# A change to a kernel

A Trainium2 kernel in raw Bass. Each change is traced through the code before it is run; then its result is given, and at the end why.

## The inputs

From the reference program:

~~~python
D_MODEL = 1024
BATCH = 1
SEQ = 256
DEPTH = 2
EPS = 1e-6
PLE_DIM = 256
N_BRANCHES = 4
CONV_CH = 512
CONV_K = 31
SSM_HEADS = 8
SSM_HEAD_DIM = 64
SSM_INNER = SSM_HEADS * SSM_HEAD_DIM
SSM_GROUPS = 2
SSM_STATE = 64
SSM_CONV = 5
SSM_CONV_CH = SSM_INNER + 2 * SSM_GROUPS * SSM_STATE
SSM_CHUNK = 128
ATT_PATTERNS = ((128, 1), (512, 4), (2048, 16))
ATT_GROUPS = len(ATT_PATTERNS)
ATT_HEADS = 8
ATT_HEAD_DIM = 64
ATT_WIDTH = ATT_HEADS * ATT_HEAD_DIM
REL_BUCKETS = 32
REL_MAX_DIST = 1024
FNET_GROUPS = 4
FNET_GROUP_DIM = 128
FNET_WIDTH = FNET_GROUPS * FNET_GROUP_DIM
FFN_DIM = 2816
N_EXPERTS = 8
TOP_K = 2
EXPERT_DIM = 3584
ATT_IN_COLS = 3 * ATT_GROUPS * ATT_WIDTH
CONV_IN_COLS = 2 * CONV_CH
SSM_IN_COLS = SSM_INNER + SSM_CONV_CH + 2 * SSM_HEADS
FNET_IN_COLS = FNET_WIDTH
OFF_CONV = ATT_IN_COLS
OFF_SSM = OFF_CONV + CONV_IN_COLS
OFF_FNET = OFF_SSM + SSM_IN_COLS
IN_COLS = OFF_FNET + FNET_IN_COLS
kernel_name = 'hybrid_parallel_mixer_encoder'
~~~

The reference program's inputs, by name, type and shape:

~~~text
x: float32 [1, 256, 1024]
p: float32 [2, 1, 256, 256]
rel_bias: float32 [32, 24]
norm_mix: float32 [2, 1024]
w_in: float32 [2, 1024, 7440]
conv_dw: float32 [2, 31, 512]
conv_dw_b: float32 [2, 512]
conv_ln_g: float32 [2, 512]
conv_ln_b: float32 [2, 512]
conv_out: float32 [2, 512, 1024]
ssm_conv_w: float32 [2, 5, 768]
ssm_conv_b: float32 [2, 768]
ssm_a_log: float32 [2, 2, 8]
ssm_dt_bias: float32 [2, 2, 8]
ssm_d: float32 [2, 8]
ssm_norm: float32 [2, 512]
ssm_out: float32 [2, 512, 1024]
attn_out: float32 [2, 512, 1024]
fnet_out: float32 [2, 512, 1024]
w_gate: float32 [2, 4, 1024, 1024]
b_gate: float32 [2, 4, 1024]
w_out: float32 [2, 1024, 1024]
norm_ffn: float32 [2, 1024]
ffn_w1: float32 [1, 1024, 2816]
ffn_w3: float32 [1, 1024, 2816]
ffn_w2: float32 [1, 2816, 1024]
moe_router: float32 [1, 1024, 8]
moe_w1: float32 [1, 8, 1024, 3584]
moe_w3: float32 [1, 8, 1024, 3584]
moe_w2: float32 [1, 8, 3584, 1024]
ple_gate: float32 [2, 1024, 1024]
ple_proj: float32 [2, 256, 1024]
final_norm: float32 [1024]
~~~

## The kernel

This version passes the check below. Parts that the changes do not touch are left out, as marked.

~~~python
from contextlib import ExitStack
import math
import numpy as np
import concourse.bass as bass
from concourse import mybir
F32 = mybir.dt.float32
F32R = mybir.dt.float32r
I32 = mybir.dt.int32
U32 = mybir.dt.uint32
ACT = mybir.ActivationFunctionType
ALU = mybir.AluOpType
AX_X = mybir.AxisListType.X
P = 128
# ... lines 14 to 20 left out
SSM_HEADS, SSM_HEAD_DIM, SSM_GROUPS, SSM_STATE, SSM_CONV = 8, 64, 2, 64, 5
SSM_INNER = SSM_HEADS * SSM_HEAD_DIM
SSM_CONV_CH = SSM_INNER + 2 * SSM_GROUPS * SSM_STATE
# ... lines 24 to 43 left out
BLK = 2048
RING = 6
# ... lines 46 to 59 left out
UNIT = BLK // 2
SLOTS = 6
# ... lines 62 to 71 left out
           ("ssm_d", SSM_HEADS), ("a_log", DT), ("dt_bias", DT),
           ("w_dt", KT * DT), ("router", KT * N_EXPERTS),
           ("p", PLE_DIM // P * SEQ))
AT = {}
PK = 0
for _name, _n in _PARAMS:
    AT[_name] = PK
    PK += _n
_CONSTS = (("ident", P), ("upto", P), ("from", P), ("before", P), ("ones", P), ("slots", P),
           ("dft_ch", 2 * P), ("dft_cos", TT * SEQ), ("dft_sin", TT * SEQ), ("experts", N_EXPERTS),
           ("gains", (2 * DEPTH + 1) * KT))
CAT = {}
CK = 0
for _name, _n in _CONSTS:
    CAT[_name] = CK
    CK += _n
FNET, CONV, SSM, ATT = range(4)
BRANCH_OF = (3, 1, 2, 0)
N_PROJ = 59
DTC = 20
SSM_HC = 3
SSM_YC = 6
RC_EXP, RC_MASK = 15, 14
T_XBC, T_Z, T_DT, T_FN, T_V = 8, 14, 18, 19, 23
T_Q = T_V + 12
HB = N_BRANCHES // 2
LATE_BLOCKS = HB * BRANCH_BLOCKS + 4
EARLY_BLOCKS = 17
# ... lines 100 to 106 stand in the diff
AK = SEQ + 2 * P
BK = TT * SEQ + 2 * P
DUALS = HP * TT
HEAD_ROWS = ATT_GROUPS * 2 * SEQ
def trunk_program(nc, x, wm, wd, we, wp, pk_in, cst_in, onehot, relb, out):
    ctx = ExitStack()
    with ctx:
        def sb(name, shape, dt=F32):
            return ctx.enter_context(nc.sbuf_tensor(name, shape, dt))
        def sem(name):
            return ctx.enter_context(nc.semaphore(name))
        scratch = nc.dram_tensor("bias_rows", [ATT_HEADS, ATT_GROUPS, 2 * SEQ], F32)
        with nc.sbuf_tensor("ring", [P, RING, BLK], F32) as ring:
# ... lines 120 to 131 stand in the diff
        gt = sb("gt", [P, 2, SEQ])
        with nc.sbuf_tensor("gate_high_c", [P, UNIT], F32R) as ghc:
            pass
        xbcp = sb("xbcp", [P, XT, SEQ + 2 * SPAD])
        with nc.sbuf_tensor("gate_high_b", [P, UNIT], F32R) as ghb:
            pass
        glu = sb("glu", [P, CT, SEQ + 2 * PAD])
        topi = sb("topi", [P, TT, 8], U32)
        cnt = sb("cnt", [P, 4])
        passes_sb = sb("passes", [P, 1], I32)
        rstd = sb("rstd", [P, SEQ])
        rms_t = sb("rms_t", [P, 2, SEQ])
        half_b = sb("half_b_gate", [P, N_BRANCHES * KT])
        mixers = ExitStack()
        def msb(name, shape, dt=F32):
            return mixers.enter_context(nc.sbuf_tensor(name, shape, dt))
        glu_a = msb("glu_a", [P, 2, 2, SEQ])
        glu_s = msb("glu_s", [P, 2, 2, SEQ])
        qk = msb("qk", [P, 2 * ATT_GROUPS, HP, SEQ])
        cvfa = msb("cvfa", [P, 2 * CT * SEQ])
        v = msb("v", [P, TT, ATT_GROUPS * ATT_WIDTH])
        ex = msb("ex", [P, 2, 6, P])
        mm_ = msb("mm", [P, 2, 6, P])
        sc = msb("sc", [P, SSM_GROUPS, 6, P])
        dts = msb("dts", [P, 8, TT * DT])
        dt_ = msb("dt", [P, TT, DT])
        dta = msb("dta", [P, TT, DT])
# ... lines 159 to 165 left out
        with nc.sbuf_tensor("mix_high", [P, KT, SEQ], F32R) as mhi:
            pass
# ... lines 168 to 189 left out
        gha = sb("gate_high_a", [P, 2, UNIT], F32R)
        whi = sb("whi", [P, SLOTS, UNIT], F32R)
        wlo = sb("wlo", [P, SLOTS, UNIT], F32R)
# ... lines 193 to 213 left out
        ps = ctx.enter_context(nc.psum_tensor("ps", [P, 8 * 512], F32))
        def bank(b, lo=0, n=512):
# ... lines 216 to 237 left out
        s_pj = sem("proj_tile_ready")
        s_pf = sem("proj_tile_copied")
# ... lines 240 to 270 left out
        s_ybs = sem("ssm_branch_ready")
# ... lines 272 to 287 left out
        s_bm = sem("mix_tile_ready")
# ... lines 289 to 332 left out
        s_phh = sem("ple_input_hi")
        s_phl = sem("ple_input_lo")
        s_pl = sem("ple_tile_ready")
        s_pg = sem("ple_gate_ready")
        s_pt = sem("ple_term_ready")
        s_out = sem("out_written")
        s_step = sem("pool_step")
        def wait_block(eng, r, j):
            eng.wait_ge(s_loaded[j % RING], (r + (j // RING + 1)) * 16)
        def load_block(eng, j, src, used=None):
            if used is not None:
                eng.wait_ge(*used)
            eng.dma_start(ring[:, j % RING, :], src).then_inc(s_loaded[j % RING], 16)
        def skip_block(eng, j, used):
            if used is not None:
                eng.wait_ge(*used)
            eng.sem_inc(s_loaded[j % RING], 16)
        def mixer_used(l, j):
            if j < PROJ_BLOCKS:
                return s_pj, l * N_PROJ + (2 * j + 2 + (1 if j >= 9 else 0))
            if j < MIX_BLOCKS - LATE_BLOCKS:
                b, k = divmod(j - PROJ_BLOCKS, BRANCH_BLOCKS)
                return s_br, l * (N_BRANCHES * KT) + (b * KT + (2, 4, 4, 6, 8, 8)[k])
            return s_tl, l * LATE_UNITS + 2 * (j - (MIX_BLOCKS - LATE_BLOCKS) + 1)
        def split_used(block):
            return s_wl, 2 * block + (2 - 2 * RING)
        def ple_used(l, j):
            return (s_pp, l + 1) if j == PLE_BLOCKS - 1 else (s_ul, l * PLE_UNITS + 2 * j + 2)
# ... lines 361 to 367 stand in the diff
            return 2 * j + 2 + (1 if j >= 9 else 0)
        def tile_w(j, half):
            return [ring[:, j % RING, k * COLS + half * P:k * COLS + half * P + P] for k in range(KT)]
        block = ctx.enter_context(nc.Block())
        @block.sync
        def _(sp):
            sp.dma_start(h[:, :, :], x).then_inc(s_x, 16)
            sp.dma_start(onehot_sb, onehot).then_inc(s_relL, 16)
            sp.dma_start(cst[:, :], cst_in).then_inc(s_cst, 16)
            sp.dma_start(pk[:, :], pk_in[0]).then_inc(s_pk, 16)
            def load_ple(l, used):
                for j in range(PLE_BLOCKS):
                    load_block(sp, j, wp[l, j], used(j))
                for j in range(PLE_BLOCKS, RING):
                    skip_block(sp, j, used(j))
            for l in range(DEPTH):
                for j in range(MIX_BLOCKS):
                    if j < RING:
                        used = ple_used(l - 1, j) if l and j < PLE_BLOCKS else None
                    else:
                        used = mixer_used(l, j - RING)
                    load_block(sp, j, wm[l, j], used)
                for j in range(MIX_BLOCKS, MIX_ROUNDS * RING):
                    skip_block(sp, j, mixer_used(l, j - RING))
                def first_used(j):
                    at = MIX_ROUNDS * RING - RING + j
                    return mixer_used(l, at) if at < MIX_BLOCKS else None
                if l < 1:
# ... lines 396 to 433 left out
        def _(pe):
# ... lines 435 to 444 left out
            def project(l):
                base = l * N_PROJ
                def room(t):
                    if t >= 4:
                        pe.wait_ge(s_pf, base + (t - 3))
# ... lines 450 to 453 left out
                def first_block():
                    for k in range(KT):
                        if k % 4 == 0:
                            pe.wait_ge(s_ed, l * (2 * EARLY_BLOCKS) + (k // 4 + 1))
                        if k % 2 == 0:
                            pe.wait_ge(s_eil, l * 4 + (k // 2 + 1))
                        for half in range(2):
                            m = three(bank(half, 0, SEQ), weights(0, k, half * P, P), (xhi[:, k, :], xlo[:, k, :]),
                                      k == 0, k == KT - 1)
                            if k == KT - 1:
                                m.then_inc(s_pj, 1)
                def product(dst, j, operands, first):
                    for k in range(KT):
                        if first and k % 4 == 0:
                            pe.wait_ge(s_ed, l * (2 * EARLY_BLOCKS) + (2 * j + k // 4 + 1))
                        m = three(dst, *operands(k), k == 0, k == KT - 1)
                    m.then_inc(s_pj, 1)
# ... lines 471 to 496 left out
                m.then_inc(s_pj, 1)
# ... lines 498 to 505 left out
                assert t == T_Q
# ... lines 507 to 513 left out
            def query_key(l, t):
                j = EARLY_BLOCKS + t // 2
                if t < 2:
                    pe.wait_ge(s_xtc, l * TT + (t + 1))
                elif t < 4:
                    pe.wait_ge(s_sc, l * 2 + (t - 1))
                else:
                    pe.wait_ge(s_pf, l * N_PROJ + (T_Q + t - 3))
# ... lines 522 to 529 left out
                m.then_inc(s_pj, 1)
            def fnet(l):
                cumsum_rows(l)
                pe.wait_ge(s_pf, l * N_PROJ + T_Q)
# ... lines 534 to 563 left out
            def ssm_prep(l):
                pe.wait_ge(s_f2c, l * FNET_GROUPS + FNET_GROUPS)
                pe.wait_ge(s_crc, l + 1)
                for g in range(SSM_GROUPS):
# ... lines 568 to 586 left out
            def cumsums(l, hh):
                for g in range(SSM_GROUPS):
                    for part in range(4):
                        d, tt = divmod(part, TT)
                        at = hh + d * SSM_HEADS + g * 4
# ... lines 592 to 594 left out
            def head_y(l, hh):
                for g in range(SSM_GROUPS):
                    pe.wait_ge(s_mm, l * SSM_HEADS + (2 * hh + g + 1))
                    for tt, parts in enumerate((((0, 0), (5, 1)), ((4, 0), (1, 1)))):
                        lo = hh * 64 + g * 256
# ... lines 600 to 602 left out
            def query_key_heads(l):
                cumsums(l, 0)
                for hh in range(SSM_HEADS // SSM_GROUPS):
                    for t in range(5):
                        query_key(l, 5 * hh + t)
                        if hh >= 2 and t == 2:
                            conv_norm(l, hh - 2)
                    head_y(l, hh)
                    if hh < SSM_HEADS // SSM_GROUPS - 1:
                        cumsums(l, hh + 1)
                for t in range(20, 24):
                    query_key(l, t)
            def ssm_out(l):
                pe.wait_ge(s_pf, l * N_PROJ + (T_Q + 22))
# ... lines 617 to 631 left out
                chain(bank(6 + m_ % 2, 0, SEQ),
                      [ring[:, out_j % RING, c * 512 + col:c * 512 + col + P] for c in range(CT)],
                      [ybr[:, b * CT + c, :] for c in range(CT)])
                for k in range(KT):
                    if k % 4 == 0 and m_ % 2 == 0:
                        pe.wait_ge(s_gl, l * (2 * HB * 4) + (b * KT + m_ + k // 4 + 1))
                    at = k * COLS + m_ % 2 * P
                    hi = k % 4 * COLS + m_ % 2 * P
                    m = three(bank(6 + m_ % 2, SEQ, SEQ),
                              (gate_slot(m_ // 2, k // 4)[:, hi:hi + P], ring_lo[:, j % RING, at:at + P]),
                              (xhi[:, k, :], xlo[:, k, :]), k == 0, k == KT - 1)
                m.then_inc(s_br, 1)
            def scores(l, d):
                i, tt = divmod(d, TT)
                if d:
                    pe.wait_ge(s_sb, l * UNITS + 2 * d)
                for g in range(ATT_GROUPS):
                    at, n = (0, SEQ) if g == 0 else (SEQ + (g - 1) * P, P)
                    key = 0 if g == 0 else (1 - tt) * P
                    for u in range(2):
                        m = pe.matmul(bank(4 + u, at, n),
                                      qk[64 * u:64 * u + 64, g, i, tt * P:tt * P + P],
                                      qk[64 * u:64 * u + 64, ATT_GROUPS + g, i, key:key + n], start=True, stop=True)
                m.then_inc(s_s, 1)
            def transposes(l, d):
                for u in range(2):
                    n = l * UNITS + 2 * d + u
# ... lines 659 to 664 stand in the diff
            def values(l, d):
                i, tt = divmod(d, TT)
                for u in range(2):
                    n = l * UNITS + 2 * d + u
                    pe.wait_ge(s_tc, n + 1)
                    if d:
                        pe.wait_ge(s_oc, n - 1)
                    col = (2 * i + u) * ATT_HEAD_DIM
                    chain(bank(2 + u, 0, ATT_HEAD_DIM), [pt[:, u, b * P:b * P + P] for b in range(4)],
# ... lines 674 to 680 stand in the diff
                    transposes(l, d)
                    if d < DUALS - 1:
                        scores(l, d + 1)
                    branch_tile(l, d // 4, 2 * d % KT + 1)
                    values(l, d)
            def attention_out(l):
                pe.wait_ge(s_oc, l * UNITS + UNITS)
                for c in range(CT):
                    for tt in range(TT):
                        m = pe.transpose(bank(c // 2, (c % 2) * SEQ + tt * P, P), ao[:, tt, c * P:c * P + P],
                                         con("ident"))
                m.then_inc(s_ot, 1)
            def three(dst, lhs, rhs, first, last):
                pe.matmul(dst, lhs[0], rhs[0], start=first, stop=False, skip_group_check=True)
                pe.matmul(dst, lhs[0], rhs[1], start=False, stop=False, skip_group_check=True)
                return pe.matmul(dst, lhs[1], rhs[0], start=False, stop=last, skip_group_check=True)
            def both(hi, lo, *at):
                return hi[at], lo[at]
            def branches(l):
                for b in range(HB, N_BRANCHES):
                    units = l * LATE_UNITS + (b - HB) * BRANCH_UNITS
                    def gate(m_):
                        pe.wait_ge(s_bm, l * (N_BRANCHES * KT) + b * KT + (m_ - 1))
                        first = m_ // 4 * 6 + (m_ % 4 // 2) * 4
                        for u in range(2):
                            pe.wait_ge(s_tl, units + (first + u + 1))
                            for k in range(4 * u, 4 * u + 4):
# ... lines 708 to 757 left out
            def dense():
                def up(c, slot, units):
                    if c is not None:
                        pe.wait_ge(s_hm, c)
                    for u in range(4):
                        pe.wait_ge(s_wl, units + (u + 1))
                        for k in (2 * u, 2 * u + 1):
                            if slot == 0 and c is None and k % 2 == 0:
                                pe.wait_ge(s_xl, u + 1)
                            for t in range(4):
                                col = (k % 2) * 512 + t * P
                                m = three(bank(t, 0, SEQ), both(whi, wlo, slice(None), (slot + u) % SLOTS,
# ... lines 770 to 772 left out
                def down(c, slot, units, par_, first=False, last=False):
                    pe.wait_ge(s_hl, c + 1)
                    for half in range(2):
                        pe.wait_ge(s_wl, units + (half + 1))
                        for m_ in range(KT):
                            m = three(bank(4 + m_ // 2, (m_ % 2) * SEQ, SEQ),
                                      both(whi, wlo, slice(None), (slot + half) % SLOTS, slice(m_ * P, m_ * P + P)),
# ... lines 780 to 810 left out
            def experts(passes):
# ... lines 812 to 819 left out
                def up_unit(cc, u, slot, units):
                    pe.wait_ge(s_wl, units + (u + 1))
                    for k in (2 * u, 2 * u + 1):
                        col = (k % 2) * 512
                        m = three(bank(cc % 2), both(xhi, xlo, slice(None), k, slice(0, P)),
                                  both(whi, wlo, slice(None), (slot + u) % SLOTS, slice(col, col + 512)),
# ... lines 826 to 946 left out
        def _(act):
# ... lines 948 to 954 left out
            def early_high(l, j):
                if j < EARLY_BLOCKS:
                    if j >= 3:
                        act.wait_ge(s_pj, l * N_PROJ + proj_tiles(j - 3))
                    elif l:
                        act.wait_ge(s_pl, (l - 1) * KT + (2, KT, 6)[j])
                    act.wait_ge(s_loaded[j % RING], (l * LAYER0_ROUNDS + (j // RING + 1)) * 16)
                    for u in range(2):
                        act.activation(whi[:, (2 * j + u) % SLOTS, :], ring[:, j % RING, u * UNIT:u * UNIT + UNIT],
                                       ACT.Copy).then_inc(s_eh, 1)
            def project(l):
                base = l * N_PROJ
                def tile(t, dst, func=ACT.Copy, rows=(0, SEQ)):
                    act.wait_ge(s_pj, base + (t + 1))
                    act.activation(dst, bank(t % 4, *rows), func).then_inc(s_pf, 1)
# ... lines 970 to 995 left out
                    early_highs(2 * pair + 3)
                    for c in range(2):
                        tile(4 * pair + 2 + c, glu_s[:, pair, c, :], ACT.Sigmoid)
                    early_highs(2 * pair + 4)
                for c in range(XT):
                    tile(T_XBC + c, xbcp[:, c, SPAD:SPAD + SEQ])
                    if c % 2:
                        early_highs(7 + c // 2)
                act.wait_ge(s_relW, 16)
                for j in range(2):
                    for tt in range(TT):
                        tile(T_Z + 2 * j + tt, z[:, tt, j * COLS:(j + 1) * COLS], ACT.Silu)
                    early_highs(10 + j)
                tile(T_DT, dts[:, 0, :], rows=(0, TT * DT))
                for g in range(FNET_GROUPS):
                    tile(T_FN + g, fu[:, g, :])
                    if g % 2:
                        early_highs(12 + g // 2)
                for j in range(6):
                    if j == 0:
                        ssm(l)
                        dt_exps(l)
                    for tt in range(TT):
                        tile(T_V + 2 * j + tt, v[:, tt, j * COLS:(j + 1) * COLS])
                    early_highs(14 + j)
                    if j >= 4:
                        query_key_highs(l, EARLY_BLOCKS + j - 4)
# ... lines 1023 to 1030 stand in the diff
                for u in range(2):
                    act.activation(qk_slot(j, u), ring[:, j % RING, u * UNIT:u * UNIT + UNIT], ACT.Copy).then_inc(s_qh, 1)
            def gate_highs(l, n):
                if n >= 4 * HB:
                    return
                j = PROJ_BLOCKS + n // 4 * BRANCH_BLOCKS + GATE_BLOCK[n % 4]
                if n >= 2:
                    act.wait_ge(s_br, l * (N_BRANCHES * KT) + 2 * (n - 2) + 2)
                else:
                    act.wait_ge(s_cvw, (l + 1) * (CT * CONV_K))
                    act.wait_ge(s_lna, (l + 1) * (CT + 1))
                act.wait_ge(s_loaded[j % RING], (l * LAYER0_ROUNDS + (j // RING + 1)) * 16)
                for u in range(2):
                    act.activation(gate_slot(n, u), ring[:, j % RING, u * UNIT:u * UNIT + UNIT], ACT.Copy).then_inc(s_gh, 1)
            def dt_exps(l):
                act.wait_ge(s_dtc, l * DTC + 3)
                act.activation(dts[:, 3, :], dts[:, 2, :], ACT.Exp).then_inc(s_dta, 1)
                act.activation(a_neg[:, :], par("a_log", 0, DT), ACT.Exp).then_inc(s_dta, 1)
            def cumsum_rows(l):
                act.wait_ge(s_cr, l + 1)
                act.activation(csr, ps[0:SSM_HEADS, 7 * 512:8 * 512], ACT.Copy).then_inc(s_crc, 1)
            def fnet(l):
                cumsum_rows(l)
                for g in range(FNET_GROUPS):
                    act.wait_ge(s_f1, l * FNET_GROUPS + (g + 1))
                    if g >= 2:
                        act.wait_ge(s_f2, l * FNET_GROUPS + (g - 1))
                    act.activation(fa[:, g % 2, :, :], bank(4 + g % 2).rearrange("p (t c) -> p t c", t=TT),
                                   ACT.Copy).then_inc(s_f1c, 1)
                    if g >= 1:
                        fnet_tokens(l, g - 1)
                fnet_tokens(l, FNET_GROUPS - 1)
            def fnet_tokens(l, g):
                act.wait_ge(s_f2, l * FNET_GROUPS + (g + 1))
                act.activation(ybr[:, FNET * CT + g, :], bank(6 if g % 2 == 0 else 3, 0, SEQ),
                               ACT.Copy).then_inc(s_f2c, 1)
            def ssm(l):
                for c in range(XT):
                    act.wait_ge(s_xc, l * (XT * SSM_CONV) + (c + 1) * SSM_CONV)
                    act.activation(xbc[:, c, :], xbc[:, c, :], ACT.Silu).then_inc(s_xa, 1)
            def conv_root(l):
                act.wait_ge(s_lnc, l * 5 + 3)
                act.activation(rms_t[:, 1, :], rms_t[:, 0, :], ACT.Sqrt).then_inc(s_lna, 1)
            def conv_silu(l):
                act.wait_ge(s_lnc, l * 5 + 5)
                for c in range(CT):
                    act.activation(ybr[:, CONV * CT + c, :], cvx[:, c, :], ACT.Silu, bias=par("ln_b", c),
                                   scale=par("ln_g", c)).then_inc(s_lna, 1)
            def query_key(l, t):
                act.wait_ge(s_pj, l * N_PROJ + (T_Q + t + 1))
                src, dst = bank(4 + t % 4, 0, SEQ), qk[:, t // HP, t % HP, :]
                if t // HP < ATT_GROUPS:
                    src = src[:, ::-1]
                if t // HP != ATT_GROUPS:
                    src = src.rearrange("p (i a) -> p a i", a=TT)
# ... lines 1086 to 1092 stand in the diff
                for part in range(4):
                    act.activation(ex[:, g, part, :], ex[:, g, part, :], ACT.Exp,
                                   bias=csn[:, part, hh + g * 4:hh + g * 4 + 1])
                act.activation(ex[:, g, 4, :], bank(g, P, P), ACT.Exp, bias=nb[:, g, 0:1])
                act.activation(ex[:, g, 5, :], bank(g, 2 * P, P), ACT.Exp, bias=nb[:, g, 1:2]).then_inc(s_ex, 1)
            def query_key_heads(l):
# ... lines 1099 to 1104 stand in the diff
                    decay(l, hh, 1)
                    for t in range(1, 4):
                        query_key(l, 5 * hh + t)
                    if hh == 3:
                        conv_root(l)
                    query_key(l, 5 * hh + 4)
                conv_silu(l)
                query_key(l, 20)
                gate_highs(l, 0)
                act.wait_ge(s_yc, l * SSM_YC + 4)
                act.activation(yst[:, 4:6], yst[:, 2:4], ACT.Sqrt).then_inc(s_ya, 1)
                for t in range(21, 24):
                    query_key(l, t)
                act.wait_ge(s_yt, l + 1)
                for c in range(CT):
# ... lines 1120 to 1125 stand in the diff
                act.wait_ge(s_br, n + (m_ + 1))
                act.wait_ge(s_bm, n + (m_ + 1))
                act.activation(gs[:, m_ % 2, :], bank(first_bank + m_ % banks, SEQ, SEQ), ACT.Tanh,
                               bias=half_b[:, bass.ds(b * KT + m_, 1)], scale=0.5).then_inc(s_sg, 1)
            def probs(l, d):
                for u in range(2):
                    act.wait_ge(s_am, l * UNITS + (2 * d + u + 1))
                    act.activation(sa[:, u, :], sa[:, u, :], ACT.Exp, bias=ast[:, u, 0:1],
                                   accum_out=ast[:, u, 1:2]).then_inc(s_e, 1)
            def copy_transposed(l, d):
                for u in range(2):
# ... lines 1137 to 1143 stand in the diff
                    if d < DUALS - 1:
                        probs(l, d + 1)
                    else:
                        late_first(l, 2)
                    gate(l, d // 4, 2 * d % KT + 1)
                    gate_highs(l, d + 2)
                    if d == DUALS - 2:
                        late_first(l, 0)
            def attention_out(l):
                act.wait_ge(s_ot, l + 1)
                for j in range(2):
                    m = act.activation(ybr[:, ATT * CT + 2 * j:ATT * CT + 2 * j + 2, ::-1].rearrange(
                        "p c (i a) -> p c a i", a=TT), bank(j).rearrange("p (c a i) -> p c a i", c=2, a=TT), ACT.Copy)
                m.then_inc(s_yba, 1)
            def late_high(u, r, j, slot=None):
                act.wait_ge(s_loaded[j % RING], (r + (j // RING + 1)) * 16)
                lo = u % 2 * UNIT
                act.activation(whi[:, u % SLOTS if slot is None else slot, :], ring[:, j % RING, lo:lo + UNIT], ACT.Copy).then_inc(s_th, 1)
            def mix_high(l, k):
                act.wait_ge(s_bm, l * (N_BRANCHES * KT) + ((N_BRANCHES - 1) * KT + 2 * k + 4))
                act.activation(mhi[:, 2 * k:2 * k + 2, :], mix[:, 2 * k:2 * k + 2, :], ACT.Copy).then_inc(s_ih, 1)
            def late_first(l, first):
                act.wait_ge(s_s, (l + 1) * DUALS)
                for u in range(first, first + 2):
                    late_high(u, l * LAYER0_ROUNDS + HB, PROJ_BLOCKS + u // 2)
            def branches(l):
                free_after = (2, 2, 4, 4, 4, 4, 6, 6, 8, 8, 8, 8)
                for b in range(HB, N_BRANCHES):
# ... lines 1172 to 1210 left out
            def high(units, first, u, r, j):
                slot = (first + u) % SLOTS
                act.wait_ge(s_loaded[j % RING], (r + (j // RING + 1)) * 16)
                act.wait_ge(s_wu, units + (u + 1))
                lo = (first + u) % 2 * UNIT
                act.activation(whi[:, slot, :], ring[:, j % RING, lo:lo + UNIT], ACT.Copy).then_inc(s_wh, 1)
# ... lines 1217 to 1297 left out
            def ple(l, n_p=None):
# ... lines 1299 to 1301 left out
                def unit(u):
# ... lines 1303 to 1305 left out
                    elif l == 0:
                        act.wait_ge(s_wu, DENSE_UNITS + (u + 1))
                    elif u == 2:
                        act.wait_ge(s_wl, n_p * PASS_UNITS + (DENSE_UNITS + FIRST_UNITS + 4))
                    act.wait_ge(s_loaded[j], (r + 1) * 16)
                    act.activation(whi[:, PLE_SLOT[l][u], :], ring[:, j, u % 2 * UNIT:u % 2 * UNIT + UNIT],
# ... lines 1312 to 1354 left out
        def _(dve):
# ... lines 1356 to 1368 left out
            def early_low(l, j):
                for u in range(2):
                    dve.wait_ge(s_eh, l * (2 * EARLY_BLOCKS) + (2 * j + u + 1))
                    cols = slice(u * UNIT, u * UNIT + UNIT)
                    dve.tensor_tensor(ring_lo[:, j % RING, cols], ring[:, j % RING, cols],
                                      whi[:, (2 * j + u) % SLOTS, :], ALU.subtract).then_inc(s_ed, 1)
            def glu_pair(l, pair):
                dve.wait_ge(s_pf, l * N_PROJ + (4 * pair + 4))
# ... lines 1377 to 1415 left out
            def ssm_conv(l, first, last):
                n = l * (XT * SSM_CONV)
                for c in range(first, last):
                    dve.wait_ge(s_pf, l * N_PROJ + (T_XBC + c + 1))
# ... lines 1420 to 1428 left out
            def time_steps(l):
                dve.wait_ge(s_pf, l * N_PROJ + (T_DT + 1))
# ... lines 1431 to 1492 left out
            def ssm_scores(l):
                for g in range(SSM_GROUPS):
# ... lines 1495 to 1502 left out
            def query_key_lows(l, n):
                for i in range(n):
                    u = qk_made[0]
                    if u == 2 * QK_BLOCKS:
                        return
                    qk_made[0] = u + 1
                    j, at = EARLY_BLOCKS + u // 2, u % 2 * UNIT
                    dve.wait_ge(s_qh, l * (2 * QK_BLOCKS) + (u + 1))
                    dve.tensor_tensor(ring_lo[:, j % RING, at:at + UNIT], ring[:, j % RING, at:at + UNIT],
                                      qk_slot(j, u % 2), ALU.subtract).then_inc(s_ql, 1)
            def gate_lows(l, n):
                if n >= 4 * HB:
                    return
                j = PROJ_BLOCKS + n // 4 * BRANCH_BLOCKS + GATE_BLOCK[n % 4]
                for u in range(2):
                    dve.wait_ge(s_gh, l * (8 * HB) + (2 * n + u + 1))
                    at = u * UNIT
                    dve.tensor_tensor(ring_lo[:, j % RING, at:at + UNIT], ring[:, j % RING, at:at + UNIT],
                                      gate_slot(n, u), ALU.subtract).then_inc(s_gl, 1)
            def ssm_heads(l):
                dve.wait_ge(s_sc, l * 2 + 2)
                dve.wait_ge(s_xtc, l * TT + TT)
                dve.wait_ge(s_cc, l * 2 + 2)
                for hh in range(SSM_HEADS // SSM_GROUPS):
                    n = l * SSM_HEADS + hh * 2
                    for g in range(SSM_GROUPS):
                        dve.wait_ge(s_r, n + (g + 1))
                        head = hh + g * 4
                        dve.tensor_tensor(nb[:, g, 0:1], bank(g, P - 1, 1), csn[:, 0, head:head + 1],
                                          ALU.add).then_inc(s_hc, 1)
                        dve.tensor_tensor(nb[:, g, 1:2], bank(g, 3 * P, 1), csn[:, 3, head:head + 1],
                                          ALU.add).then_inc(s_hc, 1)
# ... lines 1535 to 1544 stand in the diff
                    if hh < 2:
                        conv(l, CONV_LATE + 12 * hh + 6, CONV_LATE + 12 * hh + 12)
                    elif hh == 2:
# ... lines 1548 to 1554 stand in the diff
                dve.wait_ge(s_ex, n + (g + 1))
                for blocks, tt, d in ((slice(0, 5, 4), 0, 0), (slice(1, 2), 1, 0), (slice(2, 3), 0, 1),
                                      (slice(3, 6, 2), 1, 1)):
                    i = dve.scalar_tensor_tensor(out=mm_[:, g, blocks, :], in0=ex[:, g, blocks, :],
                                                 scalar=dt_[:, tt, hh + d * SSM_HEADS + g * 4:hh + d * SSM_HEADS + g * 4 + 1],
                                                 in1=sc[:, g, blocks, :], op0=ALU.mult, op1=ALU.mult)
                i.then_inc(s_md, 1)
                dve.wait_ge(s_md, n + (g + 1))
                dve.tensor_tensor(mm_[:, g, 0:2, :], mm_[:, g, 0:2, :], mm_[:, g, 2:4, :], ALU.add).then_inc(s_mm, 1)
            def head_y(l, hh, n, g):
                dve.wait_ge(s_y, n + 2)
                lo, head = hh * 64 + g * 256, hh + g * 4
                for tt in range(TT):
                    i = dve.scalar_tensor_tensor(out=ys[:, tt, lo:lo + 64], in0=xs[:, tt, lo:lo + 64],
                                                 scalar=par("ssm_d", head), in1=bank(2, g * P + tt * 64, 64),
                                                 op0=ALU.mult, op1=ALU.add)
                i.then_inc(s_yh, 1)
            def ssm_out(l):
                c0 = l * SSM_YC
                query_key_lows(l, 4)
                dve.wait_ge(s_yh, l * SSM_HEADS + SSM_HEADS)
                dve.tensor_tensor(ys[:, :, :], ys[:, :, :], z[:, :, :], ALU.mult).then_inc(s_yc, 1)
                dve.wait_ge(s_yc, c0 + 1)
                for tt in range(TT):
                    if tt:
                        dve.wait_ge(s_yc, c0 + 1 + tt)
                    dve.tensor_tensor_reduce(ysq[:, :], ys[:, tt, :], ys[:, tt, :], 1.0, 0.0, ALU.mult, ALU.add,
                                             yst[:, tt:tt + 1]).then_inc(s_yc, 1)
                dve.wait_ge(s_yc, c0 + 3)
                dve.tensor_scalar(yst[:, 2:4], yst[:, 0:2], 1.0 / SSM_INNER, EPS, ALU.mult, ALU.add).then_inc(s_yc, 1)
                dve.wait_ge(s_ya, l + 1)
                dve.reciprocal(yst[:, 6:8], yst[:, 4:6]).then_inc(s_yc, 1)
                dve.wait_ge(s_yc, c0 + 5)
                for tt in range(TT):
# ... lines 1589 to 1594 stand in the diff
                dve.wait_ge(s_sg, n + (m_ + 1))
                if b == 0:
                    dve.scalar_tensor_tensor(out=mix[:, m_, :], in0=gs[:, m_ % 2, :], scalar=1.0,
                                             in1=bank(first_bank + m_ % banks, 0, SEQ), op0=ALU.add,
                                             op1=ALU.mult).then_inc(s_bm, 1)
                    return
                dve.scalar_tensor_tensor(out=gt[:, m_ % 2, :], in0=gs[:, m_ % 2, :], scalar=1.0,
                                         in1=bank(first_bank + m_ % banks, 0, SEQ), op0=ALU.add,
                                         op1=ALU.mult).then_inc(s_bt, 1)
                dve.wait_ge(s_bt, n - (l + 1) * KT + (m_ + 1))
                dve.tensor_tensor(mix[:, m_, :], mix[:, m_, :], gt[:, m_ % 2, :], ALU.add).then_inc(s_bm, 1)
            def biased(l, d, u):
                i, tt = divmod(d, TT)
                n = l * UNITS + 2 * d + u
                dve.wait_ge(s_s, l * DUALS + (d + 1))
                if tt == 0:
                    dve.wait_ge(s_bia[i % 2], (l * HP // 2 + (i // 2 + 1)) * 64)
                if d:
                    dve.wait_ge(s_t, n - 1)
                rows = bias[i % 2][:, u, :].rearrange("p (b k) -> p b k", b=3)
                dve.scalar_tensor_tensor(out=sa[:, u, :].rearrange("p (b k) -> p b k", b=2),
                                         in0=bank(4 + u).rearrange("p (b k) -> p b k", b=2),
                                         scalar=float(ATT_HEAD_DIM) ** -0.5,
                                         in1=rows[:, 1:3, :] if tt else rows[:, 0:3:2, :],
                                         op0=ALU.mult, op1=ALU.add).then_inc(s_sb, 1)
                dve.wait_ge(s_sb, n + 1)
                dve.tensor_reduce(ast[:, u, 2:3], sa[:, u, :], AX_X, ALU.max).then_inc(s_mx, 1)
                dve.wait_ge(s_mx, n + 1)
                dve.tensor_scalar(ast[:, u, 0:1], ast[:, u, 2:3], -1.0, None, ALU.mult).then_inc(s_am, 1)
            def inverse(l, d):
                dve.wait_ge(s_e, l * UNITS + (2 * d + 2))
                dve.wait_ge(s_oc, l * UNITS + 2 * d)
                dve.reciprocal(ast[:, :, 3:4], ast[:, :, 1:2]).then_inc(s_dn, 1)
            def scaled(l, d):
                i, tt = divmod(d, TT)
                dve.wait_ge(s_dn, l * DUALS + (d + 1))
                for u in range(2):
                    dve.wait_ge(s_o, l * UNITS + (2 * d + u + 1))
                    col = (2 * i + u) * ATT_HEAD_DIM
# ... lines 1634 to 1641 stand in the diff
                    if d < DUALS - 1:
                        for u in range(2):
                            biased(l, d + 1, u)
                    gated(l, d // 4, 2 * d % KT + 1)
                    scaled(l, d)
                    gate_lows(l, d + 2)
                    if d == DUALS - 2:
                        for u in range(2):
                            late_low(l * LATE_UNITS, u, PROJ_BLOCKS)
            def late_low(units, u, j, slot=None):
                slot = u % SLOTS if slot is None else slot
                dve.wait_ge(s_th, units + (u + 1))
                lo = u % 2 * UNIT
                dve.tensor_tensor(wlo[:, slot, :], ring[:, j % RING, lo:lo + UNIT], whi[:, slot, :],
                                  ALU.subtract).then_inc(s_tl, 1)
            def mix_low(l, k):
                dve.wait_ge(s_ih, l * 4 + (k + 1))
                dve.tensor_tensor(mlo[:, 2 * k:2 * k + 2, :], mix[:, 2 * k:2 * k + 2, :], mhi[:, 2 * k:2 * k + 2, :],
                                  ALU.subtract).then_inc(s_il, 1)
            def branches(l):
                for b in range(HB, N_BRANCHES):
                    units = l * LATE_UNITS + (b - HB) * BRANCH_UNITS
                    def lows_of(first, n):
                        for u in range(first, first + n):
                            late_low(units, u, PROJ_BLOCKS + u // 2)
                    dve.wait_ge(s_lbh, l * HB + b + (1 - HB))
                    dve.tensor_tensor(hlo[:, :, :, :].rearrange("p a b t -> p (a b) t"),
                                      ybr[:, b * CT:b * CT + CT, :],
# ... lines 1670 to 1691 left out
            def low(units, first, u, r, j):
                slot = (first + u) % SLOTS
                dve.wait_ge(s_wh, units + (u + 1))
                lo = (first + u) % 2 * UNIT
                dve.tensor_tensor(wlo[:, slot, :], ring[:, j % RING, lo:lo + UNIT], whi[:, slot, :],
# ... lines 1697 to 1846 left out
            def ple_low(l, u):
                dve.wait_ge(s_uh, l * PLE_UNITS + (u + 1))
                lo = u % 2 * UNIT
                dve.tensor_tensor(wlo[:, PLE_SLOT[l][u], :], ring[:, u // 2, lo:lo + UNIT], whi[:, PLE_SLOT[l][u], :],
# ... lines 1851 to 1876 left out
            for l in range(DEPTH):
# ... lines 1878 to 1890 left out
                for j in range(14, EARLY_BLOCKS):
                    early_low(l, j)
                    conv(l, 8 * j - 88, 8 * j - 80)
                conv(l, 8 * EARLY_BLOCKS - 88, CONV_LATE - 16)
                qk_made = [0]
                query_key_lows(l, 4)
# ... lines 1897 to 1991 left out
             "before": t[:, None] < t[None], "ones": np.ones((P, P)), "slots": np.tile(t, (P, 1)),
# ... lines 1993 to 2057 left out
~~~

## The check

Each version is built for the chip and then run in the instruction-level simulator with its race detector on. The run must end, and the outputs must be finite and agree with the reference within bounds. A version can fail by a data race, a semaphore race, a deadlock, NaN or inf, wrong values, a read of memory that it has not written, or a refusal by the build. The simulator fills memory that was never written with NaN and refuses most reads of bytes that still belong to an earlier tile.

## Change 1, to the kernel above

~~~diff
--- before.py
+++ after.py
@@ -100,7 +100,8 @@
 BRANCH_UNITS, LATE_UNITS = 2 * BRANCH_BLOCKS, 2 * LATE_BLOCKS
 UNITS = ATT_HEADS * TT
 CONV_LATE = CT * CONV_K - 24
-QK_SLOTS = 4
+QK_SLOTS = 6
+QK_AHEAD = QK_SLOTS // 2
 QK_BLOCKS = PROJ_BLOCKS - EARLY_BLOCKS
 GATE_BLOCK = (0, 2, 3, 5)
 HP = ATT_HEADS // 2
@@ -120,12 +121,14 @@
             pass
         ring_lo = sb("ring_lo", [P, RING, BLK], F32R)
         h = sb("h", [P, KT, SEQ])
+        with nc.sbuf_tensor("query_key_high_x", [P, 2, UNIT], F32R) as qhx:
+            pass
         xn = sb("xn", [P, KT, SEQ])
         xhi = sb("xhi", [P, KT, SEQ], F32R)
         xlo = sb("xlo", [P, KT, SEQ], F32R)
         pk = sb("params_sb", [P, PK])
         cst = sb("constants_sb", [P, CK])
-        with nc.sbuf_tensor("query_key_high", [P, QK_SLOTS, UNIT], F32R) as qhi:
+        with nc.sbuf_tensor("query_key_high", [P, 4, UNIT], F32R) as qhi:
             pass
         mix = sb("mix", [P, KT, SEQ])
         gs = sb("gs", [P, 2, SEQ])
@@ -361,7 +364,8 @@
         def ple_round(l):
             return LAYER0_ROUNDS + MIX_ROUNDS + 1 if l else MIX_ROUNDS + DENSE_ROUNDS
         def qk_slot(j, u):
-            return qhi[:, (2 * (j - EARLY_BLOCKS) + u) % QK_SLOTS, :]
+            slot = (2 * (j - EARLY_BLOCKS) + u) % QK_SLOTS
+            return qhx[:, slot - 4, :] if slot >= 4 else qhi[:, slot, :]
         def gate_slot(n, u):
             return (ghb[:, :] if u else gha[:, 0, :]) if n % 2 == 0 else (ghc[:, :] if u else gha[:, 1, :])
         def proj_tiles(j):
@@ -659,6 +663,8 @@
                     pe.wait_ge(s_e, n + 1)
                     if d:
                         pe.wait_ge(s_tc, n - 1)
+                    else:
+                        pe.wait_ge(s_ybs, l + 1)
                     for b in range(AK // P):
                         m = pe.transpose(bank(u, b * P, P), sa[:, u, b * P:b * P + P], con("ident"))
                     m.then_inc(s_t, 1)
@@ -674,7 +680,7 @@
                           [v[:, key, g * ATT_WIDTH + col:g * ATT_WIDTH + col + ATT_HEAD_DIM]
                            for key, g in ((0, 0), (1, 0), (1 - tt, 1), (1 - tt, 2))]).then_inc(s_o, 1)
             def attention(l):
-                pe.wait_ge(s_ybs, l + 1)
+                pe.wait_ge(s_pf, l * N_PROJ + N_PROJ)
                 pe.wait_ge(s_lna, l * (CT + 1) + (CT + 1))
                 for d in range(DUALS):
                     branch_tile(l, d // 4, 2 * d % KT)
@@ -1023,8 +1029,10 @@
             def query_key_highs(l, j):
                 if j >= PROJ_BLOCKS:
                     return
-                if j >= EARLY_BLOCKS + 2:
-                    act.wait_ge(s_pj, l * N_PROJ + (T_Q + 2 * (j - EARLY_BLOCKS) - 2))
+                if j >= EARLY_BLOCKS + QK_AHEAD:
+                    act.wait_ge(s_pj, l * N_PROJ + (T_Q + 2 * (j - EARLY_BLOCKS - QK_AHEAD) + 2))
+                elif j == EARLY_BLOCKS + QK_AHEAD - 1:
+                    act.wait_ge(s_pj, l * N_PROJ + T_DT + 1)
                 else:
                     act.wait_ge(s_xc, (l + 1) * (XT * SSM_CONV))
                 act.wait_ge(s_loaded[j % RING], (l * LAYER0_ROUNDS + (j // RING + 1)) * 16)
@@ -1086,7 +1094,7 @@
                     dst = dst.rearrange("p (a i) -> p a i", a=TT)
                 act.activation(dst, src, ACT.Copy).then_inc(s_pf, 1)
                 if t % 2:
-                    query_key_highs(l, EARLY_BLOCKS + t // 2 + 2)
+                    query_key_highs(l, EARLY_BLOCKS + t // 2 + QK_AHEAD)
             def decay(l, hh, g):
                 n = l * SSM_HEADS + 2 * hh + g
                 act.wait_ge(s_hc, n * SSM_HC + SSM_HC)
@@ -1099,6 +1107,7 @@
                 for tt in range(TT):
                     act.wait_ge(s_xt, l * TT + (tt + 1))
                     act.activation(xs[:, tt, :], bank(4 + tt), ACT.Copy).then_inc(s_xtc, 1)
+                query_key_highs(l, EARLY_BLOCKS + QK_AHEAD - 1)
                 for hh in range(SSM_HEADS // SSM_GROUPS):
                     decay(l, hh, 0)
                     query_key(l, 5 * hh)
@@ -1120,6 +1129,7 @@
                     m = act.activation(ybr[:, SSM * CT + c, :], bank(c // 2, (c % 2) * SEQ, SEQ), ACT.Copy,
                                        scale=par("ssm_norm", c))
                 m.then_inc(s_ybs, 1)
+                probs(l, 0)
                 gate_highs(l, 1)
             def gate(l, b, m_, first_bank=6, banks=2):
                 n = l * (N_BRANCHES * KT) + b * KT
@@ -1137,7 +1147,6 @@
                     act.wait_ge(s_t, l * UNITS + (2 * d + u + 1))
                     act.activation(pt[:, u, :], bank(u), ACT.Copy).then_inc(s_tc, 1)
             def attention(l):
-                probs(l, 0)
                 for d in range(DUALS):
                     gate(l, d // 4, 2 * d % KT)
                     copy_transposed(l, d)
@@ -1535,10 +1544,9 @@
                         dve.tensor_tensor(ex[:, g, 0:4, :], bank(g).rearrange("p (b t) -> p b t", b=4),
                                           csp[:, :, head:head + 1].to_broadcast([P, 4, P]),
                                           ALU.min).then_inc(s_hc, 1)
-                    head_mix(l, hh, n, 0)
-                    query_key_lows(l, 1)
-                    head_mix(l, hh, n, 1)
-                    query_key_lows(l, 1)
+                    for g in range(SSM_GROUPS):
+                        head_mix(l, hh, n, g)
+                        query_key_lows(l, 1)
                     if hh < 2:
                         conv(l, CONV_LATE + 12 * hh, CONV_LATE + 12 * hh + 6)
                     query_key_lows(l, 1)
@@ -1548,7 +1556,7 @@
                         conv_center(l)
                     else:
                         conv_scale(l)
-                    query_key_lows(l, 3 if hh % 2 else 1)
+                    query_key_lows(l, 2)
                     for g in range(SSM_GROUPS):
                         head_y(l, hh, n, g)
             def head_mix(l, hh, n, g):
@@ -1589,6 +1597,8 @@
                     i = dve.tensor_scalar(ys[:, tt, :], ys[:, tt, :], yst[:, 6 + tt:7 + tt], None, ALU.mult)
                 i.then_inc(s_yc, 1)
                 gate_lows(l, 0)
+                for u in range(2):
+                    biased(l, 0, u)
                 gate_lows(l, 1)
             def gated(l, b, m_, first_bank=6, banks=2):
                 n = l * (N_BRANCHES * KT) + b * KT
@@ -1634,8 +1644,6 @@
                     dve.tensor_scalar(ao[:, tt, col:col + ATT_HEAD_DIM], bank(2 + u, 0, ATT_HEAD_DIM),
                                       ast[:, u, 3:4], None, ALU.mult).then_inc(s_oc, 1)
             def attention(l):
-                for u in range(2):
-                    biased(l, 0, u)
                 for d in range(DUALS):
                     gated(l, d // 4, 2 * d % KT)
                     inverse(l, d)
~~~

### Trace

1. The hunks, in order.
 - Constants: `QK_SLOTS` 4→6, new `QK_AHEAD` = 3.
 - SBUF: new `qhx` [P,2,UNIT] F32R, entered and left before `xn`. `qhi` keeps four slots by the literal 4.
 - `qk_slot`: slots 4 and 5 go to `qhx`.
 - PE `transposes`: a wait on `s_ybs` at d = 0.
 - PE `attention`: the head wait `s_ybs` becomes `s_pf` at `N_PROJ`.
 - ACT `query_key_highs`: waits on `s_pj` reworked.
 - ACT `query_key`: highs three blocks ahead instead of two.
 - ACT `query_key_heads`: an extra highs call before the head loop.
 - ACT: `probs(l, 0)` moves from `attention` to after the `s_ybs` increment, before `gate_highs(l, 1)`.
 - DVE `ssm_heads`: lows per head 4/6 become 5/5.
 - DVE: `biased(l, 0, u)` moves between `gate_lows(l, 0)` and `gate_lows(l, 1)`.

2. Where does `qhx` lie? 2 × 1024 × 4 = 8192 bytes, released at once, and `xn` is 8 × 256 × 4 = 8192 bytes. It covers exactly `xn`, as `ghc` and `ghb` lie over `xbcp` and `glu`. No space is added. ACT writes the slots as F32R before DVE or PE reads them, so rounding and first-write are in place.

3. Can the first `qhx` write hit a live `xn`? The new branch for block 17 + 2 = 19 waits `s_pj >= l*59 + 20`, i.e. the DT tile, in case it reads `xn`. The call sits after `project` on ACT, whose last v tile waited `s_pj >= 35`, and after the copies of `xs`. Every projection tile 0–34 is therefore complete, including those on `xhi`/`xlo`, whose production PE waited for. The printed gate and query matmuls read `xhi`, `xlo`. Whether an unprinted line reads `xn` in this window cannot be told; no printed one does.

4. Slot reuse. Blocks 17, 18, 19 use slots 0–1, 2–3, 4–5. Block 20 (k = 3) returns to slots 0–1 and waits `T_Q + 2*0 + 2`, after tiles 0 and 1, the last users of block 17. Block 24 (k = 7) waits `T_Q + 10`, and its slots 2–3 were block 21's (tiles 8, 9). Block 28 (k = 11) waits `T_Q + 18`; slots 4–5 were block 25's (tiles 16, 17). DVE's reads of a slot precede the PE use through the low product. Each wait matches the slot's previous user.

5. Are all 12 blocks made, in order? `project` makes 17 and 18, the extra call 19, t = 1, 3, …, 17 make 20–28, and t = 19, 21, 23 give j >= 29 and return. `s_qh` rises in block order to 24 per layer.

6. `ring_lo` slots: block 19 overwrites the place of block 13, whose tiles end at count 2*13 + 3 = 29. ACT's 35 is behind the `s_qh` that DVE waits for. Later blocks wait for users of block j-3, which come after block j-6. The ring load of block 23 waits for block 17 at count 37 = T_Q + 2, and its highs come at t = 7; no circle there.

7. Can the DVE lows deadlock? 4 initial, then 5 per head: hh0 u4–8, hh1 u9–13, hh2 u14–18, hh3 u19–23; total 24.
 - hh0: u4, u5 need block 19, made before the loop. u8 needs block 21, made after t = 3, whose PE operand is block 18 (u2, u3 done).
 - hh1: u10 needs block 22, at t = 5 (block 19 done). u12 needs block 23, at t = 7 (u6, u7 done).
 - hh2: u14 needs block 24, at t = 9, whose tile uses block 21 (u8, u9 done). u16 needs block 25, at t = 11. u18 needs block 26, at t = 13, behind PE's `conv_norm(l, 0)`, and DVE has issued all of `conv` and `conv_center` ahead of it.
 - hh3: u20 needs block 27, at t = 15, after ACT's `decay(3, 0)`, fed by the `s_hc` steps earlier on DVE. u22 needs block 28, at t = 17. `conv_scale` before it needs `conv_root`, after ACT's t = 18, whose block 26 ends at u19, already issued.
 No printed link closes a cycle.

8. What did the old head wait on `s_ybs` guard in PE `attention`? First, banks 6 and 7: tiles 22 and 23 sit in `bank(4 + t % 4)`. The new wait `l*59 + 59` needs all 35 + 24 copies, so both are evacuated before `branch_tile`. Second, banks 0 and 1, read by ACT's SSM output copies: `transposes` at d = 0 now waits `s_ybs` before writing `bank(u)`. Third, `ybr`: branches 0 and 1 are FNET and CONV; `s_lna` stays for CONV and `ssm_prep` waited `s_f2c`. `values` waits `s_tc`, hence follows `s_ybs`. PE needs no SSM branch data here.

9. Does ACT's early `probs(l, 0)` hang? It waits `s_am`, from DVE's `biased`, which follows the last `s_yc` and `gate_lows(l, 0)`; the latter needs `gate_highs(l, 0)`, issued by ACT after t = 20. `biased` needs `s_s` of `scores(l, 0)`. That call is not printed; the attention loop issues only d + 1, so it stands before it, and `ssm_out` opens with `s_pf` at T_Q + 22, which frees banks 4 and 5. PE waits on nothing from `probs` there in the printed lines. The `s_ybs` increment precedes `probs`, so step 8's wait is met.

10. `gate_highs(l, 1)` now follows `probs`; PE needs its lows only for m_ = 2, at d = 1. `ghc` lies over `xbcp`'s start, the bytes of `qhi` slot 3 (8192 + 2048 + 2048 = 12288). Its last user, block 27, ends with tile 21, and ACT has passed t = 23.

11. Does `biased` lose a wait by moving ahead of `gate_lows(l, 1)`? That wait on `s_gh` had implied ACT's SSM copies were issued, hence `ys` transposed. `biased` writes `sa` and `ast` and reads banks 4, 5 under `s_s`. If `sa` overlaid `ys`, the order would rest on where `scores` stands; the allocation of `sa` is left out and nothing printed shows an overlap. Counts of `s_sb`, `s_mx`, `s_am` and `s_e` are unchanged, and `scores(l, 1)` still waits `s_sb` at 2 before rewriting the banks.

12. Weighing: the riskiest new accesses are the `qhx` writes over `xn`, closed by ACT's wait for the projection tiles, and the PE writes to banks 0 and 1, closed by the relocated `s_ybs` wait. The overlays behind left-out lines are the remaining doubt. The forecast is that the version passes.

Verdict before the run: it passes the check (chance of passing: 77 in 100).

### Result

The version passed the check.

## Why change 1 passed

A near version failed with a data race:

~~~text
PsumBankConflict: PSUM bank conflict (core 0): PE WRITE(ps) and the earlier Activation READ(ps) both use PSUM bank 6, partitions 0-31, and nothing orders them: the earlier instruction is Activation instruction #207 and engine PE is only synchronized with Activation instructions through #206.
Prior Instruction I-9927 : ACT Activation wait:S[proj_tile_ready]>=58 out=[dt.float32@qk_set+5632:[[6144, 128], [1, 256]]] in=[dt.float32@ps_set+3072:[[4096, 128], [1, 2], [2, 128]], 0, 1, 0] func=ActivationFunctionType.Copy  update:S[proj_tile_copied]++1
[cut]
~~~

From that version to this one:

~~~diff
--- before.py
+++ after.py
@@ -681,4 +681,5 @@
                            for key, g in ((0, 0), (1, 0), (1 - tt, 1), (1 - tt, 2))]).then_inc(s_o, 1)
             def attention(l):
+                pe.wait_ge(s_pf, l * N_PROJ + N_PROJ)
                 pe.wait_ge(s_lna, l * (CT + 1) + (CT + 1))
                 for d in range(DUALS):
~~~

The weakest place is the head of PE `attention`. It used to wait `s_ybs`, which ACT raises after the copies of query/key tiles 22 and 23; now `branch_tile` may start writing bank 6 earlier. `pe.wait_ge(s_pf, l * N_PROJ + N_PROJ)` keeps it right: 59 per layer counts 35 projection copies and 24 query/key copies.

The near version differs by this line alone. Its message names a PE write and ACT's read `ps_set+3072`, which is 6 × 512, bank 6. That ACT instruction waits `proj_tile_ready` >= 58 = 35 + 22 + 1, so it copies tile 22, and `bank(4 + t % 4)` gives bank 6. PE was synchronized only through #206. That fits `ssm_out`'s `s_pf` wait at `T_Q + 22` = 57, which covers tiles up to 21. The message does not print the PE instruction; it is likely the first matmul of `branch_tile`. `s_lna` cannot help, since `conv_silu` precedes tile 20.

The rule, from the message and the Trainium skill's PSUM page: two engines must not use one bank and 32-partition quadrant unordered. Banks 0 and 1, the other thing the old wait guarded, are covered by `pe.wait_ge(s_ybs, l + 1)` in `transposes`. Dropping that second wait is not run.

On a chip. No chip run of this version is shown, and a pass in the simulator leaves that open.

The trace in hindsight. Step 8 decided it: it names banks 6 and 7 with tiles 22 and 23, and counts 35 + 24 copies, the very access of the near version's message. Step 3 has a false number: "waits `s_pj >= l*59 + 20`"; `T_DT + 1` is 19, the DT tile 18 counted from zero. The conclusion stands, since ACT had already waited for 35. Step 3 (other readers of `xn`), step 9 (where `scores(l, 0)` stands) and step 11 (where `sa` lies) rest on left-out lines; the pass shows no fault there in the simulator.

To carry over. When a wait at the head of a phase is moved later, list every PSUM bank that it freed for that phase, and check that the replacement's count covers the last copy out of each bank, not one tile fewer.
